# A change to a kernel

A Trainium2 kernel in raw Bass. Each change is traced through the code before it is run; then its result is given, and at the end why.

## The inputs

From the reference program:

~~~python
D_MODEL = 1024
BATCH = 1
SEQ = 1024
DEPTH = 2
N_HEADS = D_MODEL // 128
QK_NOPE_DIM = 64
QK_ROPE_DIM = 32
QK_HEAD_DIM = QK_NOPE_DIM + QK_ROPE_DIM
V_HEAD_DIM = 64
ATTN_WIDTH = N_HEADS * V_HEAD_DIM
Q_LORA_RANK = D_MODEL // 4
KV_LORA_RANK = D_MODEL // 4
ROPE_THETA = 10000.0
Q_BLOCK = 128
FOURIER_WIDTH = D_MODEL // 2
FOURIER_GROUP_DIM = 128
N_FOURIER_GROUPS = FOURIER_WIDTH // FOURIER_GROUP_DIM
N_BRANCHES = 2
NORM_EPS = 1e-6
IN_WIDTH = (Q_LORA_RANK + KV_LORA_RANK + QK_ROPE_DIM + ATTN_WIDTH
            + 2 * FOURIER_WIDTH + N_BRANCHES * D_MODEL)
DEPTH_2 = 1
D_MIX = D_MODEL
ATT_HEADS = 8
ATT_HEAD_DIM = 64
ATT_WIDTH = ATT_HEADS * ATT_HEAD_DIM
KV_LATENT = 128
IDX_HEADS = 8
IDX_DIM = 32
TOPK_MAX = 256
SSM_WIDTH = D_MIX - ATT_WIDTH
GROUP_CH = 16
N_GROUPS = SSM_WIDTH // GROUP_CH
STATE = 64
DT_MIN = 0.001
DT_MAX = 0.1
LN_EPS = 1e-5
RMS_EPS = 1e-6
DEEPNORM_ALPHA = (2 * DEPTH_2) ** 0.25
DEEPNORM_BETA = (8 * DEPTH_2) ** -0.25
def setup_inputs(seed=0):
    out = dict(first_inputs(seed))
    for name, value in second_inputs(seed + 1).items():
        if name != "x":
            out[name + "_2"] = value
    return out
def setup_inputs(seed=0):
    import zlib
    import numpy as np
    out = dict(_drawn_inputs(seed))
    spreads = {}
    factors = {'norm_g': 4.479,
     'q_latent_g': 8.0,
     'kv_latent_g': 8.0,
     'w_uq': 3.597,
     'w_ukv': 3.25,
     'q_head_g': 8.0,
     'k_head_g': 8.0,
     'w_attn_proj': 3.245,
     'b_merge': 8.0,
     'kv_norm_g_2': 8.0,
     'w_uk_2': 3.288,
     'w_uv_2': 2.678,
     'log_dt_2': 64.0,
     'a_re_2': 64.0,
     'a_im_2': 64.0,
     'b_re_2': 64.0,
     'b_im_2': 64.0,
     'c_re_2': 64.0,
     'c_im_2': 64.0,
     'b_glu_2': 64.0,
     'ln_b_2': 5.699}
    for name, (base, spread) in spreads.items():
        noise = np.random.default_rng([zlib.crc32(name.encode()), seed]).standard_normal(out[name].shape)
        drawn = base * np.exp(spread * noise) if base else spread * noise
        out[name] = __import__('jax').numpy.asarray(drawn.astype(out[name].dtype))
    for name, factor in factors.items():
        out[name] = (out[name] * factor).astype(out[name].dtype)
    return out
~~~

## The kernel

This version passes the check below. Parts that the changes do not touch are left out, as marked.

~~~python
from contextlib import ExitStack
import numpy as np
import concourse.bass as bass
from concourse import mybir
ALU = mybir.AluOpType
ACT = mybir.ActivationFunctionType
AX = mybir.AxisListType
F32 = mybir.dt.float32
F32R = mybir.dt.float32r
P = 128
S = 1024
D = 1024
NT = S // P
KD = D // P
L = 2
H = 8
QL = KVL = 256
NOPE, ROPE, VD = 64, 32, 64
QK = NOPE + ROPE
HR = ROPE // 2
AW = H * VD
FW = 512
FG = FW // P
# ... lines 24 to 29 left out
UNITS = H * NT
N_ROWS = KD + 4 + 2 * KD
ROUND = [1 + 2 * NT, 2 * NT, 8, NT, 4 * NT, NT + 1, 8, 0, 8, 8, 8 * KD, 2 * NT]
FIXED = [UNITS // 2, 0, UNITS // 2, 0, UNITS + 1, UNITS + 1, H + 1, 4 * H - 2]
CHUNKS = [(3, "c"), (1, "u"), (2, "up"), (1, "dft"), (1, "zf"), (1, "za")]
CHUNKS += [(4, f"gate{m}") for m in range(KD)] + [(1, "out0"), (1, "out1")]
W_SLOTS = 2
C_COLS = QL + KVL + ROPE
# ... lines 38 to 42 left out
CH, NG, NST = 16, 32, 64
# ... lines 44 to 46 left out
NPAIR = NG // 2
HP = NPAIR // 4
# ... lines 49 to 53 left out
NIDX = C2_GA - C2_C
# ... lines 55 to 62 left out
SEARCHED = (7, 6, 5)
SEARCH_STEPS = 32
START = [("x", 0)] + [s for t in range(NT - 1) for s in (("x", t + 1), ("c", t))] + [("c", NT - 1)]
X_FIRST = 2
C_PIECES = {(0, 0): 1, (0, 4): 2, (0, 7): 3, (1, 0): 4, (1, 4): 5}
# ... lines 68 to 80 stand in the diff
def y_parts(m):
    return [(0, 8)] if m < 3 else [(0, 2), (m, 8)] if m < 7 else [(7, 8)]
def y_back(m):
    return 2 * max(0, m - 2) + 2 * (m == 7)
class Banks:
    def __init__(self, full, free):
        self.full, self.free = full, free
        self.n = [1] * 8
    def count(self, b):
        return self.n[b]
    def take(self, b):
        self.n[b] += 1
        return self.n[b] - 1
    def skip(self, n):
        for i in range(n):
            self.n[i % 8] += 1
class Steps:
    def __init__(self, eng, sem):
        self.eng, self.sem, self.n = eng, sem, 0
# ... lines 100 to 107 left out
def build(nc, a, out):
    with ExitStack() as ctx:
        def sb(name, shape, dt=F32):
            return ctx.enter_context(nc.sbuf_tensor(name, shape, dt))
        def sb2(name, rounded, shape):
            with nc.sbuf_tensor(name, shape, F32) as plain:
                pass
            return plain, sb(rounded, shape, F32R)
        def sem(name):
            return ctx.enter_context(nc.semaphore(name))
        PS = ctx.enter_context(nc.psum_tensor("PS", [P, 8, 512], F32))
        hT, hHi = sb2("hT", "hHi", [P, KD, S])
        R0, uHi = sb2("R0", "uHi", [P, 8, 1024])
        R1, hLo = sb2("R1", "hLo", [P, 8, 1024])
        R2a, R2aR = sb2("R2a", "R2aR", [P, 4, 1024])
        R2b, R2bR = sb2("R2b", "R2bR", [P, 4, 1024])
        R3a, R3aR = sb2("R3a", "R3aR", [P, 4, 1024])
        R3b, R3bR = sb2("R3b", "R3bR", [P, 4, 1024])
        W, WR = sb2("W", "WR", [P, W_SLOTS, KD * C_COLS])
# ... lines 127 to 133 stand in the diff
        rows = rows_cos[:, 0:P]
        cosT = rows_cos[:, P:2 * P].rearrange("p (t c) -> p t c", t=NT)
        sinT = sb("sinT", [P, NT, HR])
        eps = sb("eps", [P, 1])
        pT = sb("pT", [P, N_ROWS])
        gq = sb("gq", [P, QK])
        gk = sb("gk", [P, QK])
        ssx = sb("ssx", [P, NT])
        rsx = sb("rsx", [P, NT])
        ssc = sb("ssc", [P, 2 * NT])
        ssh = sb("ssh", [P, 2, NT, H])
        rsh = sb("rsh", [P, 2, NT, H])
        kpe = sb("kpe", [P, NT, ROPE])
        kro = sb("kro", [P, NT, ROPE])
        rt, rtR = sb2("rt", "rtR", [P, 4, NT, HR])
        rtp = sb("rtp", [P, 4, NT, HR])
        negm = sb("negm", [P, UNITS])
        sums = sb("sums", [P, 2 * UNITS])
        rsum, rinv = sums[:, 0:UNITS], sums[:, UNITS:2 * UNITS]
        mark = sb("mark", [P, 1])
        epsl = sb("epsl", [P, 1])
# ... lines 155 to 158 left out
        uT = R3a
        once = R3b
        cHi, cLo = R2aR, R2bR
        fold = R3a[:, :, :].rearrange("p g (e s) -> p g e s", e=4)
        V = R2a[:, :, :].rearrange("p a b -> p (a b)").rearrange("p (j c) -> p j c", j=NT)
        fT = R3b
        odd = R3a[:, 0:2, :].rearrange("p a b -> p (a b)").rearrange("p (g s) -> p g s", g=FG)
        v_mid = R3a[0:1, 2, 0:512]
        r0 = R0[:, :, :].rearrange("p a b -> p (a b)")
        r1 = R1[:, :, :].rearrange("p a b -> p (a b)")
        q_tok = r0[:, 0:NT * H * QK].rearrange("p (t c) -> p t c", t=NT)
        stage = r0[:, NT * H * QK:NT * H * QK + 2 * NT * P].rearrange("p (s t c) -> p s t c", s=2, t=NT)
        tmp = r0[:, NT * H * QK:NT * H * QK + 1024].rearrange("p (i c) -> p i c", i=2)
        k_tok = r1[:, 0:4096].rearrange("p (t h c) -> p t h c", t=NT, h=H)
        v_tok = r1[:, 4096:8192].rearrange("p (t h c) -> p t h c", t=NT, h=H)
        r2a = R2a[:, :, :].rearrange("p a b -> p (a b)")
        Pb = [R2b[:, 0, :], R2b[:, 1, :]]
        PT = [R2b[:, 2, :], R2b[:, 3, :]]
# ... lines 177 to 182 stand in the diff
        mT = R0
        yLo = [R2aR[:, k, :] for k in range(4)] + [R3bR[:, k, :] for k in range(4)]
        yHi = [R3aR[:, 2 + j, :] if j < 2 else uHi[:, j, :] for j in range(8)]
        hTmp = [uHi[:, k, :] for k in range(KD)]
        uwHi = [R3bR[:, 2 - 2 * i, :].rearrange("p (k c) -> p k c", k=8) for i in range(2)]
# ... lines 188 to 191 left out
        cw_q7 = rtR[:, :, :, :].rearrange("p a b c -> p (a b c)")[:, 0:QL + ROPE].unsqueeze(1)
        cw_kv = cw[:, 4096 - KD * KVL:4096].rearrange("p (k c) -> p k c", k=KD)
        cwLo = WR[:, 0, :].rearrange("p (k c) -> p k c", k=KD)
        cwRaw = W[:, 0, :].rearrange("p (k c) -> p k c", k=KD)
        junk = rtp[:, :, :, :].rearrange("p a b c -> p (a b c)")
        wqHi = WR[:, 1, 0:2 * H * QK].rearrange("p (k c) -> p k c", k=2)
        wkvHi = WR[:, 1, 2304:4352].rearrange("p (k c) -> p k c", k=2)
# ... lines 199 to 208 left out
        sg = R3a[:, :, :].rearrange("p a b -> p (a b)").rearrange("p (i c) -> p i c", c=512)
        def flat(t):
            return t[:, :, :].rearrange("p a b -> p (a b)")
        r3a, r3b, r2b, hTf = flat(R3a), flat(R3b), flat(R2b), flat(hT)
# ... lines 213 to 240 left out
            m = 4 * (i % 2) + i // 2
            return w[:, 1, 0:4096].rearrange("p (k c) -> p k c", k=4)[:, :, m * P:(m + 1) * P]
        prow = r3b[:, 3328:3712].rearrange("p (i c) -> p i c", i=3)
        lrow = r3b[0:NPAIR, 3712:3714]
        drow = r3b[0:NG, 3716:3716 + CH]
# ... lines 246 to 252 stand in the diff
        apow = kpe[:, :, :].rearrange("p a b -> p (a b)").rearrange("p (i q j) -> p i q j", i=2, q=NPAIR)
        def part(t, lo, f, n=1024):
            return t[:, lo + n * (f % 2):lo + n * (f % 2) + n]
        G = [part(r3b, 0, f).rearrange("p (i q j c) -> p i q j c", i=2, q=HP, j=CL) for f in range(2)]
        st_ = [part(r3b, 0, f).rearrange("p (i q c) -> p i q c", i=2, q=HP) for f in range(2)]
# ... lines 258 to 271 left out
        qT2 = R3a
        wuk = r2b[:, 3072:3584]
        wukT = CT.rearrange("p i q c -> p (i q c)").rearrange("p (m c) -> p m c", m=4)
# ... lines 275 to 283 left out
        ki4Hi = flat(R3bR)[:, 2304:2304 + KD * 4 * ID].rearrange("p (k c) -> p k c", k=KD)
# ... lines 285 to 287 left out
        r0R, r2aR, r2bR, r3aR, r3bR = flat(uHi), flat(R2aR), flat(R2bR), flat(R3aR), flat(R3bR)
# ... lines 289 to 291 left out
        stageT = r0R[:, NT * H * QK:NT * H * QK + 2 * NT * P].rearrange("p (s t c) -> p s t c", s=2, t=NT)
# ... lines 293 to 303 left out
        full = [sem(f"bank_full{b}") for b in range(8)]
        free = [sem(f"bank_free{b}") for b in range(8)]
# ... lines 306 to 328 left out
        s_odd = sem("odd_part_copied")
        s_sq = sem("head_squares_ready")
        s_ss = sem("head_sums_ready")
        s_ssall = sem("all_head_sums_ready")
        s_hstd = sem("head_std_ready")
# ... lines 334 to 339 stand in the diff
        s_rsw = sem("sums_written")
        s_bc = sem("sums_spread")
        s_ulo = sem("h_rest_ready_for_u")
        s_uwhi = sem("u_weights_rounded")
        s_uwlo = sem("u_weights_rest_ready")
# ... lines 345 to 414 left out
        def w_tile(eng, l, i, m):
            s = loaded(eng, l, i)
            return W[:, s, 0:4096].rearrange("p (k c) -> p k c", k=8)[:, :, m * P:(m + 1) * P]
# ... lines 418 to 420 left out
        def up_weights(slot):
            return [slot[:, 0:2 * H * QK]] + [slot[:, 2 * H * QK + k * 1024:2 * H * QK + (k + 1) * 1024] for k in range(2)]
        def w_row(eng, l, i, k):
            return W[:, loaded(eng, l, i), k * 512:(k + 1) * 512]
        def unit_weights(eng, l, c):
# ... lines 426 to 428 left out
            return W[:, s, (c % 2) * 1024:(c % 2 + 1) * 1024].rearrange("p (k c) -> p k c", k=8)
        def y_weights(w, l, m, lo, hi):
            return w[:, (6 + m) % W_SLOTS, 2048 + lo * P:2048 + hi * P]
        def y_weights_hi(l, m, lo, hi):
            return WR[:, (6 + m) % W_SLOTS, 3072 + lo * P:3072 + hi * P]
# ... lines 434 to 436 left out
        def key_weights(eng):
            eng.wait_ge(w_in_slot[0], 16 * (L * W_DMAS[0] + 3))
            w = W[:, 0, 0:KD * NIDX].rearrange("p (k c) -> p k c", k=KD)[:, :, NIDX - ID:NIDX]
# ... lines 440 to 443 left out
        def _(pe):
            bk = Banks(full, free)
            pe.wait_ge(s_ident, 17)
            pe.wait_ge(s_init, 3)
            def begin(b):
                pe.wait_ge(free[b], bk.take(b))
                return PS[:, b, :]
            def turn(o, x):
                return pe.transpose(o.bitcast(F32R), x, identR[:, :])
            def weights(l, i):
                s = i % W_SLOTS
                pe.wait_ge(w_in_slot[s], 16 * (l * W_DMAS[s] + sum(n for n, _ in CHUNKS[s:i + 1:W_SLOTS])))
                return W[:, s, :]
# ... lines 457 to 479 left out
            for l in range(L):
                if l == 0:
                    rows_turn(0)
                for i, (what, t) in enumerate(START):
# ... lines 484 to 489 left out
                    for j, (lo, hi) in enumerate(((0, QL + ROPE), (QL + ROPE, C_COLS))):
# ... lines 491 to 507 left out
                for m in range(4):
# ... lines 509 to 512 left out
                    for n in range(2):
                        b = 2 * m + n
                        o = begin(b)
                        ns = slice(n * 512, (n + 1) * 512)
                        for k in range(KD):
                            if m == n == 0:
                                pe.wait_ge(s_ulo, l * KD + k + 1)
                            mm = pe.matmul(o, uwHi[m % 2][:, k, :], uHi[:, k, ns], start=(k == 0), stop=False)
                            if m == n == k == 0:
                                mm.then_inc(w_used[0], 1)
                            mm = pe.matmul(o, uwHi[m % 2][:, k, :], hLo[:, k, ns], start=False, stop=False)
                            if n == k == 0 and m > 0:
                                mm.then_inc(s_uwdone, 1)
                            mm = pe.matmul(o, uwLo[m % 2][:, k, :], uHi[:, k, ns], start=False, stop=(k == 7))
                        mm.then_inc(full[b], 1)
                wqLo = WR[:, 0, 0:2 * H * QK].rearrange("p (k c) -> p k c", k=2)
                wkvLo = WR[:, 0, 2 * H * QK:2 * H * QK + 2048].rearrange("p (k c) -> p k c", k=2)
                for i in range(4 * NT):
                    kv, t, j = i // 16, i % 16 // 2, i % 2
                    w, whi, wlo = ((4 * QK, wqHi, wqLo), (512, wkvHi, wkvLo))[kv]
# ... lines 533 to 536 left out
                    for k in range(2):
                        ch, cl = cHi[:, 2 * kv + k, t * P:(t + 1) * P], cLo[:, 2 * kv + k, t * P:(t + 1) * P]
                        cols = slice(j * w, (j + 1) * w)
# ... lines 540 to 548 left out
                for j in range(NT):
                    o = begin(j % 8)
                    e, s0 = j // 4, (j % 2) * P
                    for g in range(FG):
# ... lines 553 to 559 left out
                for g in range(FG):
                    mm = pe.matmul(o[0:1, g * P:(g + 1) * P], u_mid[:, g, 0:1], dft_d[:, 0:P], start=True, stop=True)
# ... lines 562 to 565 left out
                for g in range(FG):
                    gs = slice(g * P, (g + 1) * P)
# ... lines 568 to 580 left out
                def qk_turn(h, i):
                    pe.wait_ge(s_stage, l * 2 * H + 2 * h + i // 2 + 1)
                    b = turn_bank(h, i)
# ... lines 584 to 590 left out
                def scores(u):
                    h, t = u // NT, u % NT
                    b = 2 * (u % 2)
                    if u < 2:
                        pe.wait_ge(free[b + 1], bk.count(b + 1))
                    begin(b)
                    if t == 0:
                        for i in range(4):
# ... lines 599 to 608 stand in the diff
                    for j in range(2):
                        o = begin(4 + j)
                        for k in range(4):
                            c = 4 * j + k
                            mm = turn(o[:, k * P:(k + 1) * P], PbT[u % 2][:, c * P:(c + 1) * P])
                        mm.then_inc(full[4 + j], 1)
                    pt_count.append((bk.count(4), bk.count(5)))
                def pv_pair(u):
# ... lines 617 to 621 left out
                    at_ = slice((t // 2) * P, (t // 2 + 1) * P)
                    for k in range(NT):
                        for e in range(2):
                            mm = pe.matmul(PS[e * VD:(e + 1) * VD, 6, at_], v_tok[:, k, h, :],
# ... lines 626 to 643 left out
                def unit(c, n, o, last_used=None, part=range(KD)):
                    ns = slice(n * 512, (n + 1) * 512)
                    if n == part[0] == 0:
                        pe.wait_ge(s_wlo, l * N_SPLIT + c + 1)
                    for k in part:
# ... lines 649 to 653 left out
                        hi = hTmp[k][:, ns] if early else hHi[:, k, ns]
# ... lines 655 to 657 left out
                        mm = pe.matmul(o, wHi[c % 2][:, k, :], hLo[:, k, ns], start=False, stop=False)
# ... lines 659 to 675 left out
                for m in range(KD):
# ... lines 677 to 688 left out
                    for br in range(2, 4):
                        for n in range(2):
                            b = 4 * n + br
                            o = begin(b)
                            ns = slice(n * 512, (n + 1) * 512)
                            x = [oT, fT][br - 2]
                            for k in range(4):
                                j = 4 * (br - 2) + k
                                if m <= Y_LAST[j]:
                                    wh = y_weights_hi(l, m, j, j + 1)
                                    mm = pe.matmul(o, wh, yHi[j][:, ns], start=(k == 0), stop=False)
                                    if (br, n, k) == (2, 0, 0):
                                        mm.then_inc(s_wdone, 1)
                                    pe.matmul(o, wh, yLo[j][:, ns], start=False, stop=False)
                                    mm = pe.matmul(o, y_weights(WR, l, m, j, j + 1), yHi[j][:, ns],
                                                   start=False, stop=(k == 3))
                                else:
                                    mm = pe.matmul(o, g[:, 16 + j, :], x[:, k, ns], start=(k == 0), stop=(k == 3))
# ... lines 707 to 709 left out
                for k in range(KD):
                    pe.wait_ge(s_olo, l * 2 * KD + k + 1)
                    pe.wait_ge(s_min, l * KD + k + 1)
                    for t in range(NT):
                        o = begin(t) if k == 0 else PS[:, t, :]
                        ts_ = slice(t * P, (t + 1) * P)
                        mm = pe.matmul(o, mHi[:, k, ts_], woHi[l][k], start=(k == 0), stop=False)
                        if t == k == 0:
                            mm.then_inc(w_used[1], 1)
                        mm = pe.matmul(o, mLo[:, k, ts_], woHi[l][k], start=False, stop=False)
                        if t == 0 and k > 0:
                            mm.then_inc(s_oused, 1)
                        mm = pe.matmul(o, mHi[:, k, ts_], woLo[l][k], start=False, stop=(k == 7))
# ... lines 723 to 725 left out
                for t in range(NT):
# ... lines 727 to 732 left out
                    ts_ = slice(t * P, (t + 1) * P)
                    for k in range(KD):
                        if t == 0:
                            pe.wait_ge(s_olo, l * 2 * KD + KD + k + 1)
                        mm = pe.matmul(o, mHi[:, k, ts_], woHi[l][KD + k], start=(k == 0), stop=False)
# ... lines 738 to 741 left out
                        mm = pe.matmul(o, mLo[:, k, ts_], woHi[l][KD + k], start=False, stop=False)
                        if t == k == 0:
                            mm.then_inc(s_oused, 1)
                        mm = pe.matmul(o, mHi[:, k, ts_], woLo[l][KD + k], start=False, stop=(k == 7))
                    mm.then_inc(full[t], 1)
                    if l == L - 1 and t == 1:
# ... lines 748 to 750 left out
                        for i in range(3):
                            pe.transpose(o[:, i * NPAIR:(i + 1) * NPAIR], prow[0:NPAIR, i, :],
                                         ident[0:NPAIR, 0:NPAIR])
# ... lines 754 to 760 left out
            def weights2(i):
                sl = i % W_SLOTS
                pe.wait_ge(w_in_slot[sl], 16 * (L * W_DMAS[sl] + i // W_SLOTS + (3 if sl == 0 else 1)))
                return W[:, sl, :]
# ... lines 765 to 768 left out
            for m, n, b in IDX_GROUPS:
# ... lines 770 to 772 left out
                for k in range(KD):
                    hi, lo = (qiHi[m][:, k, :], idx_weights(WR, m)[:, k, :]) if m < 2 else (ki4Hi[:, k, :], ki4Lo[:, k, :])
# ... lines 775 to 808 left out
            def s5_kernel(f):
# ... lines 810 to 821 left out
                for k in range(HP):
                    qq = f * HP + k
                    for lo, hi in ((0, CH), (CH, P)):
                        for j, (ct, ca) in enumerate(((CT[:, 0, qq, :], ca_re[p]), (CT[:, 1, qq, :], ca_ni[p]))):
                            for i in range(2):
                                r_ = slice(NST * i, NST * i + NST)
                                c = ct[r_] if lo == 0 else ca[r_, k, 0:CL - 1, :]
                                mm = pe.matmul(PS[0:CH, 2 + i, k * P + lo:k * P + hi], Bb[r_, j, qq, :], c,
# ... lines 830 to 845 left out
            def s5_outputs(f):
# ... lines 847 to 855 left out
                for k in range(HP):
                    for j, ca in enumerate((ca_re[p], ca_ni[p])):
                        for i in range(2):
                            r_ = slice(NST * i, NST * i + NST)
                            mm = pe.matmul(PS[:, 6 + i, k * P:(k + 1) * P], X[p][r_, j, k, :], ca[r_, k, :, :],
# ... lines 861 to 867 left out
            def index_scores(i):
                t, m, n = BATCHES[i]
                w = batch_width(t, n)
                ts_, ks_ = slice(t * P, (t + 1) * P), slice(n * 512, n * 512 + w)
                for j in range(4):
                    begin(j)
                for e, (x, y) in enumerate(((qi_hi, ki_hi), (qi_hi, ki_lo), (qi_lo, ki_hi))):
                    for j in range(4):
                        r_ = slice(ID * j, ID * (j + 1))
                        mm = pe.matmul(PS[:, j, 0:w], x[r_, m, ts_], y[r_, ks_], start=(e == 0), stop=(e == 2))
# ... lines 878 to 881 left out
            for i in range(len(BATCHES)):
                index_scores(i)
                for q in u_steps(i):
                    j, k = q // KD, q % KD
                    o = begin(4 + j % 4) if k == 0 else PS[:, 4 + j % 4, :]
# ... lines 887 to 937 left out
            for m in range(4):
                pe.wait_ge(s2_gwlo, 2 * m + 2)
                for n in range(2):
                    ns = slice(n * 512, (n + 1) * 512)
                    for br in range(2):
                        b = (4 * m + 2 * n + br) % 8
                        o = begin(b)
                        hi, lo = gluHi[(2 * m + br) % 4], glu_weights(WR, 2 * m + br)
                        for k in range(4):
                            mm = pe.matmul(o, hi[:, k, :], y2Hi[:, k, ns], start=(k == 0), stop=False)
                            if m == n == br == k == 0:
                                mm.then_inc(w_used[0], 1)
                            pe.matmul(o, hi[:, k, :], y2Lo[:, k, ns], start=False, stop=False)
                            mm = pe.matmul(o, lo[:, k, :], y2Hi[:, k, ns], start=False, stop=(k == 3))
# ... lines 952 to 962 left out
            for h in range(H):
                for n in range(2):
# ... lines 965 to 967 left out
                    marks["ql", h, n] = bk.count(b)
                    r_ = slice(VD * (h % 2), VD * (h % 2) + VD)
# ... lines 970 to 973 left out
            def scores2(u):
# ... lines 975 to 982 left out
                for n in range((w + 511) // 512):
                    mm = pe.matmul(PS[:, b + n, 0:min(512, w - 512 * n)], qlT[:, h, t * P:(t + 1) * P],
# ... lines 985 to 1022 left out
            def out_half(t, n, half):
# ... lines 1024 to 1027 left out
                wo = k_of(weights2(6 + n)) if t == half == 0 else k_of(W[:, n, :])
                o = begin(6 + n) if half == 0 else PS[:, 6 + n, :]
# ... lines 1030 to 1051 left out
            last = slice((NT - 1) * P, NT * P)
            def last_ssm(n, k0):
                o = begin(n) if k0 == 4 else PS[:, n, :]
                for k in (k0, k0 + 1):
                    pe.matmul(o, mix[:, k, last], k_of(W[:, n, :])[:, k, :], start=(k == 4), stop=False)
            def last_att(n):
                for k in range(4):
                    mm = pe.matmul(PS[:, n, :], mix[:, k, last], k_of(W[:, n, :])[:, k, :], start=False, stop=(k == 3))
# ... lines 1060 to 1071 left out
        def _(sp):
            sp.dma_start(identP[:, :], a["c_ident"]).then_inc(s_ident, 16)
            def tables_in():
                sp.dma_start(dft_d[:, :], a["c_dft_d"]).then_inc(s_const, 16)
                sp.dma_start(cosT[:, :, :], a["c_cos"].rearrange("(t p) c -> p t c", p=P)).then_inc(s_const, 16)
                sp.dma_start(sinT[:, :, :], a["c_sin"].rearrange("(t p) c -> p t c", p=P)).then_inc(s_const, 16)
            def parameters(l):
                for dst, name, n in [(0, "norm_g", KD), (KD, "q_latent_g", 2), (KD + 2, "kv_latent_g", 2)]:
                    sp.dma_start(rows[dst:dst + n, :], a[name][l].rearrange("(k p) -> k p", p=P)).then_inc(s_par, 16)
                sp.dma_start(rows[KD + 4:N_ROWS, :],
                             a["b_merge"][l].rearrange("b (k p) -> (b k) p", p=P)).then_inc(s_par, 16)
            def gains(l):
                sp.dma_start(gq[:, :], a["q_head_g"][l].partition_broadcast(P)).then_inc(s_gain, 16)
                sp.dma_start(gk[:, :], a["k_head_g"][l].partition_broadcast(P)).then_inc(s_gain, 16)
            def chunk(l, i):
# ... lines 1087 to 1091 left out
                sp.wait_ge(w_used[s], takes)
                slot = W[:, s, 0:4096]
                k512 = slot.rearrange("p (k c) -> p k c", k=8)
                def load(dst, src):
                    sp.dma_start(dst, src).then_inc(w_in_slot[s], 16)
                def win(c0, w=512):
                    return a["w_in"][l, :, c0:c0 + w].rearrange("(k p) c -> p k c", p=P)
                if name == "c":
                    c = W[:, s, :].rearrange("p (k c) -> p k c", k=8)
# ... lines 1101 to 1105 left out
                elif name == "up":
                    load(slot[:, 0:2 * H * QK].rearrange("p (k c) -> p k c", k=2),
                         a["w_uq"][l].rearrange("(k p) c -> p k c", p=P))
                    load(slot[:, 2 * H * QK:2 * H * QK + 2048].rearrange("p (k c) -> p k c", k=2),
                         a["w_ukv"][l].rearrange("(k p) c -> p k c", p=P))
                elif name == "dft":
                    load(W[:, s, 0:KD * DF].rearrange("p (k c) -> p k c", k=8),
# ... lines 1113 to 1119 left out
                    g = slot[:, 0:24 * P].rearrange("p (k c) -> p k c", c=P)
                    load(g[:, 0:8, :], win(C_GA + m, P))
                    load(g[:, 8:16, :], win(C_GF + m, P))
                    load(g[:, 16:20, :], a["w_attn_proj"][l, :, m:m + P].rearrange("(k p) c -> p k c", p=P))
                    load(g[:, 20:24, :], a["w_fourier_proj"][l, :, m:m + P].rearrange("(k p) c -> p k c", p=P))
# ... lines 1125 to 1130 stand in the diff
                chunk(l, 0)
                if l == 0:
                    for t in range(X_FIRST, NT):
                        sp.dma_start(x1[:, t, :], a["x"][0, t * P:(t + 1) * P, :]).then_inc(s_xin[t], 16)
                    gains(0)
                    tables_in()
                chunk(l, 1)
                for t in range(NT):
                    sp.wait_ge(s_xin[t], 16)
                sp.wait_ge(s_xnew, l + 1)
# ... lines 1141 to 1146 stand in the diff
                sp.dma_start(rsums.rearrange("h (t p) -> (h t) p", p=P), rsT).then_inc(s_rsw, 16)
                sp.wait_ge(s_rsw, 16 * l + 16)
                for h in range(H):
                    r_ = slice(VD * (h % 2), VD * (h % 2) + VD)
                    sp.dma_start(sums_bc[r_, h // 2, :], rsums[h].partition_broadcast(VD)).then_inc(s_bc, 16)
# ... lines 1152 to 1156 left out
                sp.wait_ge(s_xsave, l * 16 + 16)
                sp.dma_start(x1[:, :, :], xres.rearrange("(t p) d -> p t d", p=P)).then_inc(s_xback, 16)
            def small(dst, src, q):
                sp.dma_start(dst, src).then_inc(q, 16)
            def load2(i, srcs):
                sl = i % W_SLOTS
                sp.wait_ge(w_used[sl], 1 + L * W_TAKES[sl] + i // W_SLOTS)
                for dst, src in srcs(W[:, sl, 0:4096]):
                    sp.dma_start(dst, src).then_inc(w_in_slot[sl], 16)
# ... lines 1166 to 1168 left out
            def idx_cols(slot):
                dst = slot[:, 0:KD * NIDX].rearrange("p (k c) -> p k c", k=KD)
                parts, at_ = [], 0
                for c0, w in ((0, KVC), (KVC + IH * ID + ID, IH), (KVC, IH * ID + ID)):
                    parts.append((dst[:, :, at_:at_ + w], a["w_in_2"][0, :, C2_C + c0:C2_C + c0 + w]
                                  .rearrange("(k p) c -> p k c", p=P)))
                    at_ += w
# ... lines 1176 to 1178 left out
            for i, n in enumerate(["a_re_2", "a_im_2"]):
                small(prow[0:NPAIR, 1 + i, :], a[n][0].rearrange("(q h) p -> q (h p)", h=2), s2_rows)
# ... lines 1181 to 1184 left out
            for i, n in enumerate(["c_re_2", "c_im_2"]):
# ... lines 1186 to 1188 left out
            for i, n in enumerate(["b_re_2", "b_im_2"]):
                small(Braw[:, i], a[n][0].rearrange("(q h) p c -> (h p) q c", h=2), s2_par)
            load2(1, cols(C2_U, SW))
            for t in range(NT):
                sp.wait_ge(free[t], marks["out", L - 1, t])
                small(xres[t * P:(t + 1) * P, :], x1[:, t, :], s_xin[t])
            load2(2, cols(C2_GA, AW))
            for f in range(4):
                if f == 2:
                    load2(3, cols(C2_GS, SW))
                if f >= 2:
                    sp.wait_ge(full[7], marks["y", f - 2])
                sp.wait_ge(s2_K, f + 1)
                for j in range(CL):
                    sp.dma_start(TT[f % 2][j * CH:(j + 1) * CH, :, j * CH:P], K16[f % 2][:, :, 0:(CL - j) * CH]
# ... lines 1204 to 1207 left out
            sp.wait_ge(full[7], marks["y", 3])
# ... lines 1209 to 1213 left out
            sp.wait_ge(full[0], marks["qlat"])
            small(lng, a["ln_g_2"][0].partition_broadcast(P), s2_ln)
            small(lnb, a["ln_b_2"][0].partition_broadcast(P), s2_ln)
            for t in range(NT):
                sp.wait_ge(s_xin[t], 32)
            for t in range(NT):
                if t >= 2:
                    sp.wait_ge(s2_od[t % 2], 16 * (t // 2))
                small(xt[t % 2], xres[t * P:(t + 1) * P, :], s2_xt[t % 2])
                if t >= 1:
                    sp.wait_ge(s2_o, t)
                    small(out[0, (t - 1) * P:t * P, :], xt[(t - 1) % 2], s2_od[(t - 1) % 2])
            for n in range(2):
                sp.wait_ge(s2_o, NT + n)
                ns = slice(n * 512, (n + 1) * 512)
                small(out[0, (NT - 1) * P:, ns], xt[(NT - 1) % 2][:, ns], s2_od[(NT - 1) % 2])
            for i in range(2):
                sp.wait_ge(s2_od[i], 16 * (NT // 2 + i))
        @block.scalar
        def _(act):
            bk = Banks(full, free)
# ... lines 1235 to 1240 left out
            def arrive(b):
                act.wait_ge(full[b], bk.take(b) + 1)
                return PS[:, b, :]
            for l in range(L):
# ... lines 1245 to 1250 left out
                def round_tile(t, b):
                    for x in b:
                        act.wait_ge(free[x], bk.count(x))
                    ts_ = slice(t * P, (t + 1) * P)
                    act.activation(uHi[:, :, ts_], hT[:, :, ts_], ACT.Copy).then_inc(s_xhi, 1)
# ... lines 1256 to 1259 left out
                def round_up_weights():
                    s = loaded(act, l, 2)
                    act.wait_ge(s_uwlo, l * 4 + 4)
                    for raw, hi in zip(up_weights(W[:, s, :]), (WR[:, 1, 0:2 * H * QK], wkvHi[:, 0, :], wkvHi[:, 1, :])):
# ... lines 1264 to 1272 left out
                for i, (what, t) in enumerate(START):
# ... lines 1274 to 1315 left out
                for i in range(4 * NT):
# ... lines 1317 to 1320 left out
                    if kv:
                        act.activation(tmp[:, i % 2, 0:4 * NOPE].rearrange("p (h c) -> p h c", h=4),
                                       o.rearrange("p (h c) -> p h c", h=4)[:, :, 0:NOPE], ACT.Square
                                       ).then_inc(s_sq, 1)
                        continue
                    sq = act.activation(tmp[:, i % 2, 0:4 * QK], o[:, 0:4 * QK], ACT.Square)
                    sq.then_inc(s_sq, 1)
                    if j == 0:
                        act.activation(q_tok[:, t, 0:4 * QK], o[:, 0:4 * QK], ACT.Copy).then_inc(free[i % 8], 1)
# ... lines 1330 to 1333 left out
                act.activation(rsh[:, :, :, :], ssh[:, :, :, :], ACT.Sqrt, bias=eps[:, :], scale=1.0 / QK
# ... lines 1335 to 1337 left out
                for g in range(FG):
# ... lines 1339 to 1343 left out
                def qk_copy(h, i):
                    o = arrive(turn_bank(h, i))
                    dst = qkT[h % 2][i // 2]
                    act.activation(dst[:, (i % 2) * 512:(i % 2 + 1) * 512], o, ACT.Copy
# ... lines 1348 to 1360 left out
                for u in range(UNITS + 1):
# ... lines 1362 to 1368 left out
                    if u < UNITS:
# ... lines 1370 to 1372 left out
                        act.activation(Pb[u % 2], PS[:, b:b + 2, :].rearrange("p a c -> p (a c)"), ACT.Exp,
# ... lines 1374 to 1412 left out
                for m in range(KD):
                    loaded(act, l, 6 + m)
                    act.activation(y_weights_hi(l, m, 0, 8), y_weights(W, l, m, 0, 8), ACT.Copy).then_inc(s_ywhi, 1)
# ... lines 1416 to 1446 left out
                bk.skip(ROUND[11])
            def flat_bank(b, lo, hi):
                return PS[:, b:b + 2, :].rearrange("p a c -> p (a c)")[:, lo:hi]
# ... lines 1450 to 1456 left out
            for m in range(2):
                act.activation(qiHi[m], idx_weights(W, m), ACT.Copy).then_inc(s2_ihi, 1)
# ... lines 1459 to 1471 left out
            for m, n, b in IDX_EVICT:
                ns = slice(n * 512, (n + 1) * 512)
# ... lines 1474 to 1476 left out
                act.activation(qi_hi[:, m, ns] if m < 2 else ki_hi[:, ns], o, ACT.Copy).then_inc(s2_qk, 1)
# ... lines 1478 to 1485 left out
            for i, b in enumerate((7, 0)):
                o = arrive(b).rearrange("p (q h c) -> p q h c", q=NPAIR, h=2)
                act.activation(CT[0:NST, i], o[0:NST, :, 0, :], ACT.Copy, scale=1.0 - 2 * i)
                act.activation(CT[NST:P, i], o[NST:P, :, 1, :], ACT.Copy, scale=1.0 - 2 * i).then_inc(free[b], 1)
# ... lines 1490 to 1527 left out
            for i, (t, m, n) in enumerate(BATCHES):
# ... lines 1529 to 1593 left out
            def glu_round(i):
                act.activation(gluHi[i % 4], glu_weights(W, i), ACT.Copy).then_inc(s2_gwhi, 1)
# ... lines 1596 to 1679 left out
        def _(dve):
            bk = Banks(full, free)
# ... lines 1682 to 1686 left out
            dve.memset(u_mid[:, :, :], 0.0).then_inc(s_init, 1)
# ... lines 1688 to 1708 left out
            def tile_rest(l, t):
                dve.wait_ge(s_xhi, l * NT + t + 1)
                ts_ = slice(t * P, (t + 1) * P)
# ... lines 1712 to 1842 left out
            for l in range(L):
# ... lines 1844 to 1921 left out
                for i in range(4 * NT):
# ... lines 1923 to 1934 left out
                    if kv:
                        dve.tensor_copy(v_tok[:, t, h0:h0 + 4, :], o4[:, :, NOPE:]).then_inc(free[b], 1)
                    elif j == 1:
                        dve.tensor_copy(q_tok[:, t, 4 * QK:8 * QK], o[:, 0:4 * QK]).then_inc(free[b], 1)
# ... lines 1939 to 1959 left out
                for g in range(FG):
                    bk.take(g)
                    bk.take(4 + g)
                    dve.wait_ge(s_odd, l * FG + g + 1)
# ... lines 1964 to 1969 left out
                def head_out(h):
# ... lines 1971 to 1973 left out
                    dst = oT[VD * (h % 2):VD * (h % 2) + VD, h // 2, :].rearrange("p (a e c) -> p e a c", e=2, c=P)
                    dve.tensor_copy(dst[:, 0], o[0:VD, :].rearrange("p (a c) -> p a c", c=P))
                    dve.tensor_copy(dst[:, 1], o[VD:P, :].rearrange("p (a c) -> p a c", c=P)).then_inc(free[6], 1)
                def qk_rest(h, i):
                    b = turn_bank(h, i)
                    o = arrive(b)
                    at_ = slice((i % 2) * 512, (i % 2 + 1) * 512)
                    dve.wait_ge(s_qkT, l * 4 * H + 4 * h + i + 1)
                    dve.tensor_tensor(qkT_lo[h % 2][i // 2][:, at_], o,
                                      qkT[h % 2][i // 2][:, at_].bitcast(F32), ALU.subtract).then_inc(free[b], 1)
# ... lines 1984 to 1990 left out
                for u in range(UNITS + 1):
# ... lines 1992 to 2000 left out
                    if u >= 1:
                        if u % 2 == 1:
                            arrive(5)
                            bk.take(4)
                            dve.tensor_copy(PT[0][:, 0:512], PS[:, 4, :]).then_inc(free[4], 1)
                            dve.tensor_copy(PT[0][:, 512:1024], PS[:, 5, :]).then_inc(free[5], 1)
# ... lines 2007 to 2048 left out
                def whole(j, n):
                    ns = slice(n * 512, (n + 1) * 512)
# ... lines 2051 to 2105 left out
                for t in range(NT):
                    add_out(1, t)
                    if l == L - 1:
                        if t == 0:
                            dve.wait_ge(s2_rows, 16 * 7)
                            dve.tensor_copy(prow[0:NPAIR, 0, :].rearrange("q (h p) -> q h p", h=2),
                                            lrow.unsqueeze(2).broadcast_to([NPAIR, 2, NST])).then_inc(s2_ld, 1)
# ... lines 2113 to 2170 left out
            for i, (m, n, b) in enumerate(IDX_EVICT):
                ns = slice(n * 512, (n + 1) * 512)
# ... lines 2173 to 2190 left out
            for i, (t, m, n) in enumerate(BATCHES):
                w = batch_width(t, n)
                for j in range(4):
# ... lines 2194 to 2196 left out
                    src, dst = rl[r % 4][:, 0:w], sel[t][:, n * 512:n * 512 + w]
                    wt = wtok[:, t, 4 * m + j:4 * m + j + 1]
                    if m == j == 0:
                        dve.tensor_scalar(dst, src, wt, None, ALU.mult).then_inc(s2_acc, 1)
# ... lines 2201 to 2308 left out
            for h in range(H):
                b = (2 + 2 * h) % 8
                dve.wait_ge(full[b], marks["ql", h, 1])
# ... lines 2312 to 2422 left out
        def _(pool):
# ... lines 2424 to 2428 left out
            for l in range(L):
# ... lines 2430 to 2439 left out
                pool.tensor_copy(u_mid[:, :, 0:1], once[:, :, QF:QF + 1]).then_inc(s_fold, 1)
# ... lines 2441 to 2522 left out
            def skip(f):
                p = f % 2
                if f >= 1:
                    pool.wait_ge(s2_K, f)
                pool.wait_ge(free[3], marks["kernel", f])
                gs = slice(2 * HP * f, 2 * HP * (f + 1))
                st.link(pool.tensor_tensor(dtmp, ident[0:CH, 0:CH].unsqueeze(1).broadcast_to([CH, 2 * HP, CH]),
                                           DT[:, gs].unsqueeze(2).broadcast_to([CH, 2 * HP, CH]), ALU.mult))
                add(K16[p][:, :, 0:CH], K16[p][:, :, 0:CH], dtmp).then_inc(s2_K, 1)
# ... lines 2532 to 2687 left out
~~~

## The check

Each version is built for the chip and then run in the instruction-level simulator with its race detector on. The run must end, and the outputs must be finite and agree with the reference within bounds. A version can fail by a data race, a semaphore race, a deadlock, NaN or inf, wrong values, a read of memory that it has not written, or a refusal by the build. The simulator fills memory that was never written with NaN and refuses most reads of bytes that still belong to an earlier tile.

## Change 1, to the kernel above

~~~diff
--- before.py
+++ after.py
@@ -68,13 +68,16 @@
 def start_banks(i):
     return (1 + 2 * i) % 8, (2 + 2 * i) % 8
 def qk_steps(h):
-    return [1, 2, 3, 5] if h == 1 else [NT * (h - 1) + n for n in (-1, 1, 3, 5)]
+    return [1, 2, 3, 4] if h == 1 else [NT * (h - 1) + n for n in (-1, 1, 2, 3)]
 QK_TURNS = {u: (h, i) for h in range(1, H) for i, u in enumerate(qk_steps(h))}
 H_ROUND = {50: (0, 1), 52: (2, 3), 54: (4, 5), 56: (6,), 58: (7,)}
 H_REST = {56: 0, 58: 1, 60: 2, 62: 3}
 X1_BANK = [0, 2, 4, 0, 2, 4, 6, 0]
 IDX_GROUPS = [(0, 0, 2), (1, 0, 4), (2, 0, 6), (2, 1, 7), (0, 1, 3), (1, 1, 5)]
 IDX_EVICT = [(2, 0, 6), (2, 1, 7), (0, 0, 2), (1, 0, 4), (0, 1, 3), (1, 1, 5)]
+MOVES = 15
+def c_rows(h, n):
+    return slice(64 * (h % 2) + 32 * n, 64 * (h % 2) + 32 * n + 32)
 def turn_bank(h, i):
     return 4 + i if h == 0 else 7
 Y_LAST = [6, 6, 2, 3, 4, 5, 6, 7]
@@ -127,7 +130,9 @@
         identP, identR = sb2("ident", "identR", [P, P])
         ident = identR[:, :].bitcast(F32)
         dft_d = sb("dft_d", [P, 2 * P])
-        u_mid = sb("u_mid", [P, FG, P])
+        u_mid, kC = sb2("u_mid", "k_rope_rest", [P, FG * P])
+        u_mid = u_mid[:, :].rearrange("p (g c) -> p g c", g=FG)
+        kC_in = u_mid.rearrange("p g c -> p (g c)")
         with nc.sbuf_tensor("signs", [P, S], mybir.dt.int8) as signs:
             pass
         rows_cos = sb("rows_cos", [P, 2 * P])
@@ -177,6 +182,10 @@
         qkT = [[R3aR[:, i, :], R3aR[:, 2 + i, :]] for i in range(2)]
         qk_lo = WR[:, 1, 0:4096].rearrange("p (i s) -> p i s", i=4)
         qkT_lo = [[qk_lo[:, i, :], qk_lo[:, 2 + i, :]] for i in range(2)]
+        qC = [x.rearrange("p a b c -> p (a b c)") for x in (rtR[:, :, :, :],)] + [WR[:, i, 4096:4352] for i in range(2)]
+        qC_in = [x.rearrange("p a b c -> p (a b c)") for x in (rt[:, :, :, :],)] + [W[:, i, 4096:4352] for i in range(2)]
+        qk_hi_in = [R3a[:, i, :] for i in range(4)]
+        qk_lo_in = W[:, 1, 0:4096].rearrange("p (i s) -> p i s", i=4)
         oT = R2a
         rsT = rows[UNITS:P, :]
         sums_bc = R3a
@@ -246,7 +255,7 @@
         craw = r3b[:, 0:1024].rearrange("p (i c) -> p i c", i=8)
         lam = r3b[:, 1024:1072].rearrange("p (i q) -> p i q", i=3)
         scr = r3b[:, 1088:1088 + 40 * NPAIR].rearrange("p (i q) -> p i q", i=40)
-        CT = flat(u_mid).rearrange("p (i q c) -> p i q c", i=2, q=NPAIR)
+        CT = u_mid.rearrange("p g c -> p (g c)").rearrange("p (i q c) -> p i q c", i=2, q=NPAIR)
         Bb = rt[:, :, :, :].rearrange("p a b c -> p (a b c)").rearrange("p (i q c) -> p i q c", i=2, q=NPAIR)
         Braw = r3b[:, 1728:2240].rearrange("p (i q c) -> p i q c", i=2, q=NPAIR)
         s5c = gk[:, 0:3 * NPAIR].rearrange("p (i q) -> p i q", i=3)
@@ -334,6 +343,7 @@
         s_hrs = sem("head_rstd_ready")
         s_stage = sem("qk_staged")
         s_qkT = sem("qkT_rounded")
+        s_moved = sem("qk_rows_moved")
         s_nm = sem("neg_max_ready")
         s_o = sem("head_output_ready")
         s_rsT = sem("sums_turned")
@@ -599,10 +609,24 @@
                             if h == 0 or i == 3:
                                 pe.wait_ge(free[4 + i], bk.count(4 + i))
                     (qh, kh), (ql, kl) = qkT[h % 2], qkT_lo[h % 2]
-                    for n in range(2):
-                        for i, (x, y) in enumerate(((qh, kh), (qh, kl), (ql, kh))):
-                            mm = pe.matmul(PS[:, b + n, :], x[:, t * P:(t + 1) * P],
-                                           y[:, n * 512:(n + 1) * 512], start=(i == 0), stop=(i == 2))
+                    ts_ = slice(t * P, (t + 1) * P)
+                    if h == 0:
+                        for n in range(2):
+                            for i, (x, y) in enumerate(((qh, kh), (qh, kl), (ql, kh))):
+                                mm = pe.matmul(PS[:, b + n, :], x[:, ts_],
+                                               y[:, n * 512:(n + 1) * 512], start=(i == 0), stop=(i == 2))
+                    else:
+                        if t == 0:
+                            pe.wait_ge(s_moved, 16 * MOVES * (l * (H - 1) + h))
+                        for i, (x, y) in enumerate(((qh, kh), (ql, kl))):
+                            for n in range(2):
+                                pe.matmul(PS[:, b + n, :], x[:, ts_], y[:, n * 512:(n + 1) * 512],
+                                          start=(i == 0), stop=False)
+                        q_rope = qC[max(0, t // 2 - 1)]
+                        at_ = slice(t % 4 * P, (t % 4 + 1) * P) if t < 4 else slice(t % 2 * P, (t % 2 + 1) * P)
+                        for n in range(2):
+                            r = c_rows(h, n)
+                            mm = pe.matmul(PS[:, b + n, :], q_rope[r, at_], kC[r, :], start=False, stop=True)
                     mm.then_inc(full[b], 1)
                 def p_turn(u):
                     pe.wait_ge(free[2 * (u % 2)], bk.count(2 * (u % 2)))
@@ -1125,6 +1149,32 @@
                 else:
                     n0 = 512 * int(name[3])
                     load(k512, a["w_out"][l, :, n0:n0 + 512].rearrange("(k p) c -> p k c", p=P))
+            bk = Banks(full, free)
+            def move_rows(l, h):
+                qh, kh = qk_hi_in[h % 2], qk_hi_in[2 + h % 2]
+                ql, kl = qk_lo_in[:, h % 2, :], qk_lo_in[:, 2 + h % 2, :]
+                moved = MOVES * (l * (H - 1) + h - 1)
+                bk.take(7)
+                bk.take(7)
+                sp.wait_ge(free[7], bk.count(7))
+                sp.dma_start(qh[QK:P, :], ql[NOPE:QK, :]).then_inc(s_moved, 16)
+                for n in range(2):
+                    r = c_rows(h, n)
+                    sp.dma_start(qC_in[0][r, :], qh[NOPE:QK, 0:512]).then_inc(s_moved, 16)
+                    sp.dma_start(qC_in[1][r, :], qh[NOPE:QK, 512:768]).then_inc(s_moved, 16)
+                    sp.dma_start(qC_in[2][r, :], qh[NOPE:QK, 768:1024]).then_inc(s_moved, 16)
+                sp.wait_ge(s_moved, 16 * (moved + 7))
+                sp.dma_start(ql[NOPE:P, :], ql[0:NOPE, :]).then_inc(s_moved, 16)
+                sp.wait_ge(s_moved, 16 * (moved + 8))
+                sp.dma_start(ql[0:NOPE, :], qh[0:NOPE, :]).then_inc(s_moved, 16)
+                for n in range(2):
+                    ns = slice(512 * n, 512 * n + 512)
+                    bk.take(7)
+                    sp.wait_ge(free[7], bk.count(7))
+                    sp.dma_start(kh[QK:P, ns], kh[NOPE:QK, ns]).then_inc(s_moved, 16)
+                    sp.dma_start(kC_in[c_rows(h, n), :], kl[NOPE:QK, ns]).then_inc(s_moved, 16)
+                    sp.wait_ge(s_moved, 16 * (moved + 11 + 3 * n))
+                    sp.dma_start(kl[NOPE:P, ns], kh[0:NOPE, ns]).then_inc(s_moved, 16)
             sp.wait_ge(s_init, 3)
             parameters(0)
             for l in range(L):
@@ -1141,6 +1191,14 @@
                 sp.dma_start(xres.rearrange("(t p) d -> p t d", p=P), x1[:, :, :]).then_inc(s_xsave, 16)
                 for i in range(2, 5):
                     chunk(l, i)
+                for n in ROUND[:7]:
+                    bk.skip(n)
+                for h in range(1, H):
+                    move_rows(l, h)
+                for b, n in enumerate(FIXED):
+                    bk.n[b] += n - (4 * (H - 1) if b == 7 else 0)
+                for n in ROUND[7:]:
+                    bk.skip(n)
                 sp.wait_ge(s_o, l + 1)
                 chunk(l, 5)
                 sp.wait_ge(s_rsT, l + 1)
~~~

### Trace

1. The hunks in order.
 - `qk_steps` moves the head turns earlier; `MOVES = 15` and `c_rows` are new.
 - `u_mid` becomes a plain/rounded pair with `kC` (512 columns), and `kC_in` is its plain flat view.
 - `qC` and `qC_in` name `rt` (512 columns) and columns 4096:4352 of both `W` slots; `qk_hi_in` and `qk_lo_in` are plain views of R3a and `W` slot 1.
 - `CT` is respelled without `flat`.
 - `s_moved` is a new semaphore.
 - `scores` replaces six matmuls by 2+2+2 for h ≥ 1.
 - The sync queue gains a `Banks` object and `move_rows`, which makes 15 DMAs per head.
 - The sync loop skips `ROUND[:7]`, moves heads 1 to 7, then adds `FIXED` and `ROUND[7:]`.

2. Is the packed algebra right? `qh[96:128]` takes ql rope and `kh[96:128]` takes kh rope, so the first product is qh·kh plus ql_rope·kh_rope. `ql` becomes [qh nope, ql nope] and `kl` becomes [kl nope, kh nope], which gives both cross terms of the 64 nope rows. `qC`·`kC` supplies qh_rope·kl_rope. All terms are present once.

3. Are the new operands legal? `c_rows` gives 0, 32, 64 or 96 with 32 rows, and both operands start on the same row. The Trainium skill's TensorE page names those four starts. The two short matmuls go to different banks, `b` and `b + 1`, so the row tiles do not share one. `q_rope` index: t=0..3 gives 0 with columns t*128; t=4,5 gives 1; t=6,7 gives 2. Columns end at 512, 256 and 256, matching the buffers (KD*C_COLS = 8*544 = 4352).

4. Are the bytes rounded? The DMAs use the plain names on both sides, so no cast arises, and the sources were written by rounding writes to `qkT` and `qkT_lo`. The bits are copied unchanged.

5. Does the s_moved arithmetic hold? Per head: 1 + 6 = 7, wait `moved + 7`; then 8, wait 8; then 9; for n=0: 10, 11, wait 11, 12; for n=1: 13, 14, wait 14, 15. Each wait equals everything issued so far, so no later increment can fill it. The tensor engine waits `16 * MOVES * (l * 7 + h)`: for l=0, h=1 that is 240, which is all 15. This chain is sound by itself.

6. What must be true before the first move? It reads `ql[NOPE:QK, :]`, all 1024 columns. Those columns come from `qk_rest(h, 0)` and `qk_rest(h, 1)`, each ending in `.then_inc(free[b], 1)` with b = 7 for h ≥ 1. The sync queue therefore has to wait until both evictions are counted.

7. What is the count of bank 7 when attention begins? The seven skipped rounds are 17+16 for START, 8 for u, 8, 32 for up, NT+1 for dft and 8 for the `bk.take(g)`, `bk.take(4 + g)` pairs. Call the sync queue's resulting count N; `free[7]` equals N when all of that is evicted. This matches the use of `bk.count(b)` elsewhere as "all earlier tiles freed".

8. Is head 0 inside N? `turn_bank(0, i)` returns `4 + i`, so head 0's i=3 turn uses bank 7, and `qk_rest(0, 3)` increments `free[7]`. `FIXED[4]` is `UNITS + 1` = 65: 64 probability turns plus one head-0 turn. `FIXED[6]` is H + 1 = 9 likewise. So head 0's turns are counted in `FIXED`, not in `ROUND[:7]`, and `FIXED[7]` = 30 holds 28 turns of heads 1 to 7 plus two others, head 0's being one.

9. Where does the sync queue add those two? Only after the head loop: `bk.n[b] += n - (4 * (H - 1) if b == 7 else 0)` adds 30 - 28 = 2 at the end. Head 0's tile, however, is freed before any turn of head 1.

10. Run h=1, l=0. The queue takes twice and waits `free[7]` ≥ N + 2. Real increments are: N+1 from `qk_rest(0, 3)`, N+2 from `qk_rest(1, 0)`, N+3 from `qk_rest(1, 1)`. The wait passes once columns 0:512 of q are done. The DMA then reads `ql[64:96, 512:1024]` with nothing ordering it after the Vector write of `qk_rest(1, 1)`. It also writes `qh[96:128, 512:1024]`, where `qk_copy` writes `dst[:, 512:1024]` over all partitions.

11. Does another wait close it? Before the first `sp.dma_start` of `move_rows` stands only that `free[7]` wait; earlier ones come before the head turns. `QK_TURNS` puts head 1's turns i=0 and i=1 in steps 1 and 2, so the second half is produced after the wait can pass.

12. The same slip on the k side: n=0 waits N + 3, which is q's second half, then reads `kh[NOPE:QK, 0:512]` and `kl[NOPE:QK, 0:512]` before `qk_rest(1, 2)` is known finished. n=1 waits N + 4, again one tile short. Middle head h=4 keeps the offset: it has 12 earlier sync takes, while the real number is 13. Head 7 is the same.

13. Other places. Between layers the totals agree, because the missing 2 are added. `u_mid` is read before attention only in column 0 in the visible matmul, and rewritten by Pool in the next layer behind that layer's dependency chain. Whether `rt` is used by the staging of later heads is in lines left out; the verdict does not need it. The early waits cannot deadlock, since they ask for too little.

14. Ranking: the off-by-one on `free[7]` is on the first move of head 1 and on every schedule leaves a DMA unordered against Vector and Scalar writes of the same SBUF rows. Wrong scores would follow, but the race detector should meet the unordered pair first. The forecast is a data race.

Verdict before the run: it fails with a data race (chance of passing: 6 in 100).

### Result

The version read memory that it had not written, or went out of bounds.

~~~text
RuntimeError: Attempt to read data for sbuf tensor W (id: 20) accessed memory that's potentially conflicting with
  - WR (line 114, 
~~~

## Trying a fix

The message, cut after `WR (line 114,`, refuses a read through `W` of bytes that belong to `WR`; 114 is the allocation in `sb`. `qk_rest` writes `ql` through `qkT_lo`, a view of `WR`, but the first DMA of `move_rows` reads it through `qk_lo_in`, a view of `W`. `qk_hi_in` reads `R3aR` bytes as `R3a` in the same way, and the DMA destinations `qC_in`, `kC_in` and the packed rows are written plain while the matmuls read rounded names. A repair has to use one name for writer and reader; `bitcast(F32)` of the rounded views does so without a casting DMA, which SP cannot issue. Separately, the count of steps 8 to 12 lacks head 0's tile in bank 7, so it is taken before the head loop and subtracted from `FIXED` afterwards.

~~~diff
--- before.py
+++ after.py
@@ -133,5 +133,5 @@
         u_mid, kC = sb2("u_mid", "k_rope_rest", [P, FG * P])
         u_mid = u_mid[:, :].rearrange("p (g c) -> p g c", g=FG)
-        kC_in = u_mid.rearrange("p g c -> p (g c)")
+        kC_in = kC[:, :].bitcast(F32)
         with nc.sbuf_tensor("signs", [P, S], mybir.dt.int8) as signs:
             pass
@@ -184,7 +184,7 @@
         qkT_lo = [[qk_lo[:, i, :], qk_lo[:, 2 + i, :]] for i in range(2)]
         qC = [x.rearrange("p a b c -> p (a b c)") for x in (rtR[:, :, :, :],)] + [WR[:, i, 4096:4352] for i in range(2)]
-        qC_in = [x.rearrange("p a b c -> p (a b c)") for x in (rt[:, :, :, :],)] + [W[:, i, 4096:4352] for i in range(2)]
-        qk_hi_in = [R3a[:, i, :] for i in range(4)]
-        qk_lo_in = W[:, 1, 0:4096].rearrange("p (i s) -> p i s", i=4)
+        qC_in = [x.bitcast(F32) for x in qC]
+        qk_hi_in = [R3aR[:, i, :].bitcast(F32) for i in range(4)]
+        qk_lo_in = qk_lo.bitcast(F32)
         oT = R2a
         rsT = rows[UNITS:P, :]
@@ -1194,8 +1194,9 @@
                 for n in ROUND[:7]:
                     bk.skip(n)
+                bk.take(7)
                 for h in range(1, H):
                     move_rows(l, h)
                 for b, n in enumerate(FIXED):
-                    bk.n[b] += n - (4 * (H - 1) if b == 7 else 0)
+                    bk.n[b] += n - (4 * (H - 1) + 1 if b == 7 else 0)
                 for n in ROUND[7:]:
                     bk.skip(n)
~~~

Every moved row is now read and written under the name its other users have, with the same bits and no cast. For head 1 the waits become N + 3, N + 4 and N + 5, which cover both q halves and then each k half, and the layer total stays 30. The risks are a build rule that wants rounding producers for every write to a rounded tensor, and left-out users of `rt` during staging. Passing is somewhat more likely than not. Chance of passing: 56 in 100.

The patched version passed the check.

The run confirms the two repairs together (the patched version was not run on a chip). It tested no hunk alone, so neither the need to rename the destinations nor a race report from the short `free[7]` count is proven. The wait one tile later is order that the first move needs. The patch cures and gives up no part of the change: all 15 moves per head and the packed matmuls stay, and the printed lines show no other place to mend.

## Why change 1 failed

`sb2` allocates a plain float32 tensor, closes it, and puts a rounded one over the same addresses. The deciding rule is the check's: most reads of bytes that still belong to another tile are refused. Before the change `qk_rest` was safe because it reads the rounded tensor under its own name with a `bitcast`. That the first DMA of `move_rows` is the refused instruction is likely, since the message names only tensors.

For this message only the checker objects: both names give the same address and the same bits, so the renaming satisfies the ownership check without changing the data. The `free[7]` wait one short is a separate ordering fault that could harm a chip (not run).

The trace in hindsight. Step 4 stopped short at "The DMAs use the plain names on both sides, so no cast arises". That is true of the dtype, but the step took it as enough for a plain name to read what a rounded name wrote. It named `qkT` and `qkT_lo` as the writers of the sources, but never set that against the check's rule on bytes that still belong to another tile.

The proper spelling stood in `ident = identR[:, :].bitcast(F32)`, which reaches rounded bytes as float32 without leaving the rounded tensor.

Step 14 therefore ranked the wrong fault first. The count in steps 8 to 12 holds, and the patched version mends it: it adds `bk.take(7)` before the head loop and subtracts `4 * (H - 1) + 1`, leaving 30 - 29 = 1 to add later. Whether the race detector would have reported it was not run.

To carry over. When a change adds DMAs over bytes that have a plain and a rounded tensor, check which name wrote them last and read through that tensor with a bitcast; equal addresses do not satisfy the simulator's ownership check.
